# A change to a kernel

A Trainium2 kernel in Tile. Each change is traced through the code before it is run; then its result is given, and at the end why.

## The inputs

From the reference program:

~~~python
D_MODEL = 1024
BATCH = 1
SEQ = 1024
DEPTH = 1
CHUNK = 64
Q_BLOCK = 128
A_HEADS = 8
A_HEAD_DIM = 64
A_WIDTH = A_HEADS * A_HEAD_DIM
IDX_HEADS = 4
IDX_DIM = 64
TOPK_MAX = 256
REL_BUCKETS = 32
REL_MAX_DIST = 128
SSM_GROUPS = 16
SSM_GROUP_CH = 16
SSM_WIDTH = SSM_GROUPS * SSM_GROUP_CH
SSM_STATE = 64
DT_MIN = 0.001
DT_MAX = 0.1
MEM_TOKENS = 256
MEM_HEADS = 4
MEM_HEAD_DIM = 64
MEM_WIDTH = MEM_HEADS * MEM_HEAD_DIM
N_BRANCHES = 3
FFN_DIM = 2816
NORM_EPS = 1e-6
IN_SPLITS = (A_WIDTH, A_HEAD_DIM, A_HEAD_DIM, IDX_HEADS * IDX_DIM, IDX_DIM, IDX_HEADS,
             SSM_WIDTH, MEM_WIDTH, N_BRANCHES * D_MODEL)
W_IN_COLS = (A_WIDTH + 2 * A_HEAD_DIM + IDX_HEADS * IDX_DIM + IDX_DIM + IDX_HEADS
             + SSM_WIDTH + MEM_WIDTH + N_BRANCHES * D_MODEL)
kernel_name = 'hybrid_dsa_s5_memory_macaron_block'
~~~

The reference program's inputs, by name, type and shape:

~~~text
x: float32 [1, 1024, 1024]
mem: float32 [1, 256, 1024]
ffn1_norm: float32 [1, 1024]
ffn1_w_in: float32 [1, 1024, 5632]
ffn1_w_out: float32 [1, 2816, 1024]
mix_norm: float32 [1, 1024]
w_in: float32 [1, 1024, 4548]
a_q_gain: float32 [1, 64]
a_k_gain: float32 [1, 64]
rel_bias: float32 [32, 8]
w_o_a: float32 [1, 512, 1024]
ssm_lambda_re: float32 [1, 16, 64]
ssm_lambda_im: float32 [1, 16, 64]
ssm_log_dt: float32 [1, 16]
ssm_b_re: float32 [1, 16, 64, 16]
ssm_b_im: float32 [1, 16, 64, 16]
ssm_c_re: float32 [1, 16, 16, 64]
ssm_c_im: float32 [1, 16, 16, 64]
ssm_d: float32 [1, 256]
w_glu: float32 [1, 256, 2048]
mem_norm: float32 [1, 1024]
w_mem_kv: float32 [1, 1024, 512]
m_q_gain: float32 [1, 64]
m_k_gain: float32 [1, 64]
w_o_m: float32 [1, 256, 1024]
w_out: float32 [1, 1024, 1024]
ffn2_norm: float32 [1, 1024]
ffn2_w_in: float32 [1, 1024, 5632]
ffn2_w_out: float32 [1, 2816, 1024]
final_norm: float32 [1, 1024]
~~~

## The kernel

This version passes the check below. Parts that the changes do not touch are left out, as marked.

~~~python
from contextlib import ExitStack, contextmanager
import concourse.bass as bass
import concourse.tile as tile
from concourse import mybir
from concourse._compat import with_exitstack
F32 = mybir.dt.float32
F16 = mybir.dt.float16
BF = mybir.dt.bfloat16
I32 = mybir.dt.int32
AF = mybir.ActivationFunctionType
OP = mybir.AluOpType
AX = mybir.AxisListType
PSUM = bass.MemoryType.PSUM
DRAM = bass.MemoryType.DRAM
P = 128
S = 1024
# ... lines 17 to 20 left out
NF = FFN // P
# ... lines 22 to 42 left out
class Engine:
    def __init__(self, model, name, engine):
        self.model, self.name, self.engine = model, name, engine
    def __getattr__(self, op):
        f = getattr(self.engine, op)
        def emit(*a, **k):
            r = f(*a, **k)
            self.model.count(self.name, op, [x for x in list(a) + list(k.values()) if isinstance(x, bass.AP)],
# ... lines 51 to 53 left out
class Model:
# ... lines 55 to 63 left out
    def tile(self, t, bufs):
        ring = self.slots.setdefault(t.tensor.slot_key(), [])
        ring.append(t.tensor.name)
        if len(ring) > bufs:
            self.ring[t.tensor.name] = self.last.get(ring[-bufs - 1], 0.0)
        return t
    def grains(self, ap):
# ... lines 71 to 73 left out
        size, row = mybir.dt.size(ap.dtype), ap.ap[0][0]
        lo = (ap.offset % row if row else ap.offset) * size
        hi = lo + sum((c - 1) * st for st, c in list(ap.ap)[1:]) * size
# ... lines 77 to 94 left out
        at = max([self.t[e]] + [self.ring.get(a.tensor.name, 0.0) for a in outs])
# ... lines 96 to 174 left out
class WBlock:
# ... lines 176 to 178 left out
        self.stage, self.at = 0, 0.0
    def rows_ready(self):
        return all(g.rows is None or g.rows.done for g in self.segs)
# ... lines 182 to 192 left out
    def sumsq(self):
        kb, nc = self.kb, self.kb.nc
        for g in self.segs:
            g.ss = kb.small.tile([P, 3], F32, name="wss", tag="wss", bufs=8)
            if g.rows is not None:
                g.rq = kb.small.tile([P, g.nk], F32, name="wrq", tag="wrq", bufs=4)
                for k in range(g.nk):
                    nc.scalar.activation(kb.junk(g.cols), g.w[:, k], AF.Square, accum_out=g.rq[:, k:k + 1])
                g.nss = 1
            else:
                g.nss = 0
                for c0 in range(0, g.n, S):
                    c1 = min(g.n, c0 + S)
                    nc.scalar.activation(kb.junk(c1 - c0), g.f[:, c0:c1], AF.Square, accum_out=g.ss[:, g.nss:g.nss + 1])
# ... lines 207 to 279 left out
class Rows:
# ... lines 281 to 285 left out
    def put(self, k, src, view=lambda a: a):
# ... lines 287 to 289 left out
        nc.scalar.activation(view(kb.junk(S)), src, AF.Square, accum_out=t[:, 0:1])
# ... lines 291 to 298 left out
class Builder:
# ... lines 300 to 325 left out
    def psum(self, name, mm, ms, lg=0, ao=0):
        with self.tc.tile_pool(name=name, bufs=1, space=PSUM) as self.ps:
            self.n_ps = {"mm": mm, "ms": ms, "lg": lg, "ao": ao}
            yield self.ps
    def bank(self, tag, dt=F32):
        n = self.n_ps[tag]
        return self.nc.tile(self.ps.tile([P, 2048 // mybir.dt.size(dt)], dt, name=tag, tag=tag, bufs=n), n)
    def mm(self):
        return self.bank("mm")
    def ms(self):
        return self.bank("ms")
# ... lines 337 to 353 left out
    def exp(self, out, x, pool, tag):
        nc = self.nc
        sh = list(x.shape)
        t = [pool.tile(sh, F32, name=f"ex{i}", tag=f"ex{i}{tag}") for i in range(3)]
# ... lines 358 to 379 left out
    def load_gains(self, gains):
# ... lines 381 to 383 left out
        for i, g in enumerate(gains):
            nc.sync.dma_start(rows[i * ND:(i + 1) * ND], g.rearrange("o (k p) -> (o k) p", p=P))
        pt = self.ms()
# ... lines 387 to 390 left out
        for i in range(n):
            nc.scalar.activation(self.junk(ND), self.gcol[:, i], AF.Square, scale=32.0, accum_out=ss[:, i:i + 1])
        pt = self.ms()
# ... lines 394 to 402 left out
    def head_gains(self, gq, gk, name):
        nc = self.nc
        r = self.small.tile([P, 2, 64], F32, name="hgr", tag="hgr", bufs=2)
        for i, g in enumerate((gq, gk)):
            nc.scalar.dma_start(r[:, i], g.to_broadcast([P, 64]))
        row = self.const.tile([P, 64], F32, name=name)
# ... lines 409 to 420 left out
    def load_x(self, x, xa, xd, pool):
# ... lines 422 to 428 left out
        for half in range(2):
            v = self.small.tile([P, 4], F32, name="nv", tag="nv", bufs=2)
            y = self.small.tile([P, 4], F32, name="ny", tag="ny", bufs=2)
            for i in range(4):
                nc.scalar.activation(self.junk(D), xt[4 * half + i], AF.Square, accum_out=v[:, i:i + 1])
# ... lines 434 to 442 left out
            for k in range(ND):
                pt = self.bank("lg")
# ... lines 445 to 457 left out
    def rstd_row(self, ss, n_out):
        nc = self.nc
        n = HT // P
        pt = self.ms()
# ... lines 462 to 468 left out
        pr = self.bank("lg")
# ... lines 470 to 490 left out
    def square_add(self, ss, x, first):
        nc = self.nc
        if first:
            nc.scalar.activation(sp(ss), x, AF.Square)
        else:
            sq = self.t2("sq")
            nc.scalar.activation(sp(sq), x, AF.Square)
            nc.vector.tensor_tensor(ss, ss, sq, op=OP.add)
    def matmul3(self, out, w, x, nk, swap=False, ks=None):
        nc = self.nc
        for k in range(nk) if ks is None else ks:
            for i, (a, b) in enumerate(((0, 0), (1, 0), (0, 1)) if swap else ((0, 0), (0, 1), (1, 0))):
# ... lines 503 to 516 left out
    def ffn_in(self, name, pool, a, rows, xa, before=None):
# ... lines 518 to 520 left out
        for i, (f, half) in enumerate(self.head_order(NF)):
# ... lines 522 to 543 left out
    def out_stage(self, blocks, rows, new_xo, xd_in, per, m, done):
# ... lines 545 to 551 left out
        for i, (d, half) in enumerate(order):
# ... lines 553 to 565 left out
            yield from done(d, half, acc, w, xo.pop((d, half)), (k1 - k0) * 0.648)
# ... lines 567 to 576 left out
    def bias_strip(self, rel_bias, pool):
# ... lines 578 to 580 left out
        row = pool.tile([8, 384], F32, name="rbrow")
# ... lines 582 to 587 left out
        pt = self.ms()
# ... lines 589 to 601 left out
        for h in range(0, 8, 2):
# ... lines 603 to 605 left out
            nc.scalar.activation(o, pt, AF.Copy, scale=self.ca[:, 0:1])
# ... lines 607 to 610 left out
        pt = self.ms()
# ... lines 612 to 614 left out
    def key_parts(self, pool, k, n, out, scale=None):
# ... lines 616 to 625 left out
        for j in range(2):
            pt = self.bank("ms", F16)
            for i in range(n):
                nc.tensor.transpose(pt[:, i * P:(i + 1) * P], kh[:, i, j].rearrange("p a d -> p (a d)"), self.ident_h)
            o = out(j)
            src = pt[:, 0:n * P]
            if len(o.shape) > 2:
                src = src.rearrange("p (i h n) -> p i h n", i=2, h=n // 2)
            nc.scalar.activation(o, src, AF.Copy)
            yield None
    def mem_kv(self, pool, mem, w):
        nc = self.nc
        t = pool.tile([P, 2, D], F32, name="mt")
        nc.gpsimd.dma_start(t, mem.rearrange("(i p) d -> p i d", p=P))
        wt = [pool.tile([P, ND, 256], F32, name="mw"), t.rearrange("p i d -> p (i d)").rearrange("p (k c) -> p k c", k=ND)]
        nc.gpsimd.dma_start(wt[0], w[:, 0:256].rearrange("(k p) c -> p k c", p=P))
        ss = self.small.tile([P, 2], F32, name="mss", bufs=1)
        y = self.small.tile([P, 2], F32, name="msy", bufs=1)
        yield "dep"
        for i in range(2):
            nc.scalar.activation(self.junk(D), t[:, i], AF.Square, accum_out=ss[:, i:i + 1])
        nc.vector.tensor_scalar(ss, ss, 1.0 / D, EPS, op0=OP.mult, op1=OP.add)
        self.rsqrt(y, ss, "m")
        for i in range(2):
            nc.vector.tensor_scalar(t[:, i], t[:, i], y[:, i:i + 1], None, op0=OP.mult)
        yield "dep"
        mT = pool.tile([P, ND, 256], F32, name="mT")
        for k in range(0, ND, 2):
            pt = self.ms()
            for j in range(2):
                for i in range(2):
                    nc.tensor.transpose(pt[:, (2 * j + i) * P:(2 * j + i + 1) * P],
                                        t[:, i, (k + j) * P:(k + j + 1) * P], self.ident)
            for j in range(2):
                nc.scalar.activation(mT[:, k + j], pt[:, j * 256:(j + 1) * 256], AF.Copy,
                                     scale=self.gcol[:, 4, k + j:k + j + 1])
            yield None
        nc.gpsimd.dma_start(wt[1], w[:, 256:512].rearrange("(k p) c -> p k c", p=P))
        yield "dep"
        kt = pool.tile([P, 2, 4, 64], F32, name="mkt")
        mk = pool.tile([P, 2, 4, 2, P], F16, name="mkp")
        mv = pool.tile([P, 2, 256], F32, name="mvp")
        self.mk = self.dram.tile([P, 2, 4, 2, P], F16, name="mk")
        self.mv = self.dram.tile([P, 2, 256], F32, name="mv")
        for j in range(2):
            for i in range(2):
                pt = self.ms()
                for k in range(ND):
                    nc.tensor.matmul(pt[:, 0:256], mT[:, k, i * P:(i + 1) * P], wt[j][:, k], start=k == 0, stop=k == ND - 1)
                o = kt[:, i].rearrange("p h d -> p (h d)") if j == 0 else mv[:, i]
                nc.scalar.activation(o, pt[:, 0:256], AF.Copy)
                yield None
            if j == 0:
                sq = pool.tile([P, 8, 64], F32, name="msq")
                k8 = kt.rearrange("p i h d -> p (i h) d")
                self.head_norm(k8, 8, sq)
                nc.vector.tensor_tensor(k8, k8, self.ggm[:, None, :].to_broadcast([P, 8, 64]), op=OP.mult)
                yield "dep"
                yield from self.key_parts(pool, k8, 8, lambda p: mk[:, p].rearrange("p h i n -> p i h n"))
                nc.gpsimd.dma_start(self.mk, mk)
        nc.gpsimd.dma_start(self.mv, mv)
        sv = self.small.tile([P, 1], F32, name="msv", bufs=1)
        nc.scalar.activation(self.junk(HT), mv.rearrange("p i c -> p (i c)"), AF.Square, accum_out=sv)
        yield "dep"
        self.cross_pow2(sv, 1, self.mvs)
        nc.vector.tensor_scalar(self.mvs[:, 2:3], self.mvs[:, 0:1], INV_MUL, None, op0=OP.mult)
        yield None
    def s5_load(self, pool, lam_re, lam_im, log_dt, b_re, b_im, c_re, c_im, d):
        nc = self.nc
        NQ, C = 8, 16
        tile_ = lambda n, sh: pool.tile(sh, F32, name="p" + n)
        rows, ldt, d_t = tile_("rows", [16, P]), tile_("ldt", [8, 2]), tile_("d", [16, 16])
        bs = [tile_(f"b{i}", [P, NQ, C]) for i in range(2)]
        cs_in = [tile_(f"ci{i}", [P, P]) for i in range(2)]
        nc.gpsimd.dma_start(rows[0:8], lam_re.rearrange("(q r) p -> q (r p)", r=2))
        nc.gpsimd.dma_start(rows[8:16], lam_im.rearrange("(q r) p -> q (r p)", r=2))
        nc.gpsimd.dma_start(ldt, log_dt.rearrange("(q r) -> q r", r=2))
        for i, (b, c) in enumerate(((b_re, c_re), (b_im, c_im))):
            nc.gpsimd.dma_start(bs[i], b.rearrange("(q r) p c -> (r p) q c", r=2))
            for r in range(2):
                nc.gpsimd.dma_start(cs_in[i][:, r * 64:(r + 1) * 64], c.rearrange("(q r) c p -> r q c p", r=2)[r])
        nc.gpsimd.dma_start(d_t, d.rearrange("(g c) -> g c", c=16))
        self.s5_in = rows, ldt, bs, cs_in, d_t
    def s5_params(self, pool):
# ... lines 710 to 722 stand in the diff
        nc.vector.tensor_copy(dt8, dte[:, :, None].to_broadcast([8, 2, 64]))
        yield "dep"
        pt = self.ms()
        nc.tensor.transpose(pt[:, 0:16], rows, self.ident[:16, :16])
        nc.tensor.transpose(pt[:, 16:24], dt8.rearrange("q r p -> q (r p)"), self.ident[:8, :8])
        lam = tile_("lam", [P, 3, NQ])
        nc.vector.tensor_copy(lam.rearrange("p a q -> p (a q)"), pt[:, 0:24])
        lr, li, dt = lam[:, 0], lam[:, 1], lam[:, 2]
        pt = self.ms()
        for i in range(2):
            nc.tensor.transpose(pt[:, i * P:(i + 1) * P], cs_in[i], self.ident)
        nc.tensor.transpose(pt[0:16, 2 * P:2 * P + 16], d_t, self.ident[:16, :16])
        cs = [tile_(f"c{i}", [P, NQ, C]) for i in range(2)]
        for i in range(2):
            nc.vector.tensor_copy(cs[i].rearrange("p q c -> p (q c)"), pt[:, i * P:(i + 1) * P])
        dT = tile_("dT", [16, 16])
        nc.vector.tensor_copy(dT, pt[0:16, 2 * P:2 * P + 16])
        yield "dve"
        s8 = lambda n: tile_(n, [P, NQ])
        x, mag, th, k = s8("x"), s8("mag"), s8("th"), s8("k")
        self.mul(x, lr, dt)
        self.exp(mag, x, pool, "b")
        self.mul(th, li, dt)
        nc.vector.tensor_scalar(k, th, 0.15915494309189535, MAGIC, op0=OP.mult, op1=OP.add)
        nc.vector.tensor_scalar(k, k, -MAGIC, None, op0=OP.add)
        for c in TWO_PI:
            nc.vector.scalar_tensor_tensor(th, k, -c, th, op0=OP.mult, op1=OP.add)
        nc.vector.tensor_scalar(th, th, -PI, PI, op0=OP.max, op1=OP.min)
        yield "dve"
        E = tile_("e", [P, 2, NQ])
        cth, sth = E[:, 0], E[:, 1]
        nc.scalar.activation(sth, th, AF.Sin)
        nc.scalar.activation(cth, th, AF.Sin, scale=0.5)
        self.mul(cth, cth, cth)
        nc.vector.tensor_scalar(cth, cth, -2.0, 1.0, op0=OP.mult, op1=OP.add)
        PW = tile_("pw", [P, L + 1, 2, NQ])
        nc.vector.memset(PW[:, 0, 0], 1.0)
        nc.vector.memset(PW[:, 0, 1], 0.0)
        self.mul(PW[:, 1, 0], mag, cth)
        self.mul(PW[:, 1, 1], mag, sth)
        t = tile_("t8", [P, 4, NQ])
        for n in (1, 2, 4):
            w = [PW[:, n:n + 1, j].to_broadcast([P, n, NQ]) for j in range(2)]
            a = [PW[:, 1:n + 1, j] for j in range(2)]
            self.cmul([PW[:, n + 1:2 * n + 1, j] for j in range(2)], w, a, t[:, 0:n])
        yield "dve"
        den, a1, f0, f1, u = s8("den"), s8("a1"), s8("f0"), s8("f1"), s8("u")
        self.mul(den, lr, lr)
        self.mul(u, li, li)
        nc.vector.tensor_tensor(den, den, u, op=OP.add)
        nc.vector.reciprocal(den, den)
        ar, ai = PW[:, 1, 0], PW[:, 1, 1]
        nc.vector.tensor_scalar(a1, ar, -1.0, None, op0=OP.add)
        self.mul(f0, a1, lr)
        self.mul(u, ai, li)
        nc.vector.tensor_tensor(f0, f0, u, op=OP.add)
        self.mul(f0, f0, den)
        self.mul(f1, ai, lr)
        self.mul(u, a1, li)
        nc.vector.tensor_tensor(f1, f1, u, op=OP.subtract)
        self.mul(f1, f1, den)
        bb = [tile_(f"bb{i}", [P, NQ, C]) for i in range(2)]
        big = [tile_(f"big{i}", [P, NQ, P]) for i in range(2)]
        tb = tile_("bigt", [P, NQ, P])
        bc = lambda a: a[:, :, None].to_broadcast([P, NQ, C])
        self.cmul(bb, [bc(f0), bc(f1)], bs, tb[:, :, 0:C])
        yield "dve"
        v = lambda a, n: a[:, :, n * C:(n + 1) * C]
        for n in range(L):
            w = [bc(PW[:, n, j]) for j in range(2)]
            self.cmul([v(b, n) for b in big], w, bb, v(tb, n))
            yield "dve"
        cn = tile_("cn", [P, NQ, C])
        nc.vector.tensor_scalar(cn, cs[1], -1.0, None, op0=OP.mult)
        yield "dep"
        for q in range(0, NQ, 2):
            pt = self.ms()
            for j in range(2):
                for i in range(2):
# ... lines 802 to 808 stand in the diff
        for r in range(2):
            rs = slice(r * 64, (r + 1) * 64)
            pt = self.ms()
            for q in range(NQ):
                o = pt[:, q * C:(q + 1) * C]
                nc.tensor.matmul(o, big[0][rs, q], cs[0][rs, q], start=True, stop=False)
                nc.tensor.matmul(o, big[1][rs, q], cn[rs, q], start=False, stop=True)
            nc.vector.tensor_copy(mr[:, r], pt[:, 0:P].rearrange("p (q c) -> p q c", c=C))
        dd = tile_("dd", [16, 16, C])
        nc.vector.tensor_tensor(dd, self.ident[:16, None, :16].to_broadcast([16, 16, C]),
# ... lines 819 to 825 stand in the diff
            self.cmul([v(b, n) for b in big], w, cs, v(tb, n))
# ... lines 827 to 833 stand in the diff
            self.mul(u, e[0], e[0])
            self.mul(u2, e[1], e[1])
            nc.vector.tensor_tensor(u, u, u2, op=OP.add)
            nc.vector.tensor_scalar(u, u, -0.5, 1.5, op0=OP.mult, op1=OP.add)
            self.mul(e[0], e[0], u)
            self.mul(e[1], e[1], u)
        e = [cth, sth]
        sq = [s8("sq0"), s8("sq1")]
        for i in range(3):
            self.mul(mag, mag, mag)
        for i in range(3):
            self.cmul(sq, e, e, u)
            unit(sq)
            e, sq = sq, e
        yield "dve"
        tab = [tile_(f"tab{i}", [P, NQ, P]) for i in range(2)]
        nc.vector.memset(tab[0][:, :, 0:1], 1.0)
        nc.vector.memset(tab[1][:, :, 0:1], 0.0)
        n = 1
        while n < P:
            w = [a[:, :, None].to_broadcast([P, NQ, n]) for a in e]
            self.cmul([a[:, :, n:2 * n] for a in tab], w, [a[:, :, 0:n] for a in tab], tb[:, :, 0:n])
            n *= 2
            if n < P:
                self.cmul(sq, e, e, u)
                unit(sq)
                e, sq = sq, e
            yield "dve"
        big0 = big[0]
        self.mul(tb, tab[0], tab[0])
        self.mul(big0, tab[1], tab[1])
        nc.vector.tensor_tensor(tb, tb, big0, op=OP.add)
        nc.vector.tensor_scalar(tb, tb, -0.5, 1.5, op0=OP.mult, op1=OP.add)
# ... lines 867 to 876 stand in the diff
        nc.scalar.activation(sq, x, AF.Square)
        v = self.small.tile([P, n], F32, name="hv", tag="hv", bufs=2)
        y = self.small.tile([P, n], F32, name="hy", tag="hy", bufs=2)
        nc.vector.tensor_reduce(v, sq, axis=AX.X, op=OP.add)
        nc.vector.tensor_scalar(v, v, 1.0 / 64, EPS, op0=OP.mult, op1=OP.add)
        self.rsqrt(y, v, "h")
        nc.vector.tensor_tensor(x, x, y[:, :, None].to_broadcast([P, n, 64]), op=OP.mult)
    def query_turn(self, xh, out):
        nc = self.nc
        for i0 in range(0, xh.shape[1], 8):
            pt = self.bank("ms", F16)
            for i in range(8):
                nc.tensor.transpose(pt[:, i * P:(i + 1) * P], xh[:, i0 + i].rearrange("p a d -> p (a d)"), self.ident_h)
            nc.scalar.activation(out(i0), pt.rearrange("p (t h n) -> p t h n", t=2, h=4), AF.Copy)
            yield None
    def tok_unit(self, w, n, tok):
        self.stream.begin(w)
        o = self.mm()
        for k0 in range(0, ND, 4):
            self.matmul3(o[:, 0:n], tok, lambda i, k: w.hl[:, i, k, 0:n], ND, swap=True, ks=range(k0, k0 + 4))
            if k0 == 0:
                yield None
        self.stream.end(w)
        return o
    def feat_unit(self, w, c0, hv, half):
        self.stream.begin(w)
        o = self.mm()
        for k0 in range(0, ND, 4):
            self.matmul3(o, lambda i, k: w.hl[:, i, k, c0:c0 + P], lambda i, k: hv[:, k, i, half * HT:(half + 1) * HT], ND,
                         ks=range(k0, k0 + 4))
            if k0 == 0:
                yield None
        self.stream.end(w)
        return o
    def idx_main(self, w, hv):
        nc = self.nc
        for half in range(2):
            yield f"h2.{half}"
            xh = self.hp.tile([P, 16, 2, 64], F16, name="xh", tag="xh", bufs=2)
            self.qh[half] = xh
            for i in range(4):
                t = 4 * half + i
                o = yield from self.tok_unit(w, 324, lambda j, k: hv[:, k, j, t * P:(t + 1) * P])
                ss = self.small.tile([P, 3], F32, name="qss", tag="qss", bufs=2)
                nc.scalar.activation(self.junk(256), o[:, 0:256], AF.Square, accum_out=ss[:, 0:1])
                self.pow2(ss[:, 0:1], ss[:, 1:2], ss[:, 2:3])
                nc.vector.tensor_scalar(self.wi[:, 1, t], ss[:, 1:2].to_broadcast([P, 4]), INV_MUL / 16, w.inv,
                                        op0=OP.mult, op1=OP.mult)
                x = xh[:, 4 * i:4 * i + 4]
                ov = o[:, 0:256].rearrange("p (h d) -> p h d", h=4)
                nc.scalar.activation(x[:, :, 0], ov, AF.Copy, scale=ss[:, 2:3])
                nc.vector.scalar_tensor_tensor(x[:, :, 1], ov, ss[:, 2:3], x[:, :, 0], op0=OP.mult, op1=OP.subtract)
                nc.scalar.activation(self.kf[:, t], o[:, 256:320], AF.Copy)
                nc.scalar.activation(self.junk(64), o[:, 256:320], AF.Square, accum_out=self.kss[:, t:t + 1])
                nc.scalar.activation(self.wi[:, 0, t], o[:, 320:324], AF.Copy, scale=w.inv)
                if t % 2:
                    self.sched.fire(f"qi{t // 2}")
                if t == 7:
                    self.sched.fire("ki")
                yield None
    def idx_side(self, pool, w):
        nc = self.nc
        qT = pool.tile([P, 8, 4, P], F16, name="qiT")
        kT = pool.tile([P, 2, S], F16, name="kiT")
        for j in range(4):
            yield f"qi{j}"
            x = self.qh[j // 2][:, 8 * (j % 2):8 * (j % 2) + 8]
            yield from self.query_turn(x, lambda i: qT[:, 2 * j:2 * j + 2])
        self.sched.fire("qt")
        yield "ki"
        sc = self.small.tile([P, 3], F32, name="ksc", bufs=1)
        self.cross_pow2(self.kss, 8, sc)
        nc.vector.tensor_scalar(sc[:, 2:3], sc[:, 0:1], INV_MUL, w.inv, op0=OP.mult, op1=OP.mult)
        nc.vector.scalar_tensor_tensor(self.wi[:, 0], self.wi[:, 0], sc[:, 2:3], self.wi[:, 1], op0=OP.mult, op1=OP.mult)
        yield "dep"
        yield from self.key_parts(pool, self.kf, 8, lambda p: kT[:, p], scale=sc[:, 1:2])
        yield "dep"
        for b in TOPK_ORDER:
            W = P * (b + 1)
            wk = self.wk[b]
            for c0 in range(0, W, HT):
                c1 = min(W, c0 + HT)
                n = c1 - c0
                for h in range(4):
                    pt = self.bank("lg")
# ... lines 962 to 976 left out
    def bit_step(self, thr, k, up, d):
# ... lines 978 to 984 left out
        old = self.bit30.to_broadcast(list(thr.shape)) if k is None else thr
        nc.vector.tensor_tensor(thr, old, d, op=OP.bitwise_xor)
    def topk_act(self):
# ... lines 988 to 993 left out
        for i, b in enumerate(blocks):
# ... lines 995 to 997 left out
        for k in [None] + list(range(30, -1, -1)):
            for i, b in enumerate(blocks):
# ... lines 1000 to 1010 left out
        nc.vector.tensor_copy(lo, d)
        nc.vector.tensor_scalar(e, hi, 32768.0, 2.0, op0=OP.is_ge, op1=OP.mult)
        nc.vector.scalar_tensor_tensor(lo, lo, -1.0, e, op0=OP.add, op1=OP.add)
        nc.vector.tensor_scalar(e, lo, 0.0, None, op0=OP.is_lt)
        nc.vector.scalar_tensor_tensor(e, lo, 65536.0, e, op0=OP.is_ge, op1=OP.subtract)
        nc.vector.tensor_tensor(hi, hi, e, op=OP.add)
        nc.vector.scalar_tensor_tensor(lo, e, -65536.0, lo, op0=OP.mult, op1=OP.add)
        nc.vector.tensor_copy(d, hi)
        nc.vector.tensor_scalar(d, d, 16, None, op0=OP.logical_shift_left)
        nc.vector.tensor_copy(low, lo)
        nc.vector.tensor_tensor(low, low, d, op=OP.bitwise_or)
        yield "dve"
        for i, b in enumerate(blocks):
            nc.vector.tensor_scalar(self.pick[:, 0:P * (b + 1)], self.wk[b], tf[:, i:i + 1], 0.0, op0=OP.is_ge, op1=OP.add,
                                    accum_out=acc[:, i:i + 1])
            yield "dve"
        nc.vector.tensor_scalar(d, acc, float(TOPK), -1.0, op0=OP.is_ge, op1=OP.mult)
        nc.vector.tensor_tensor(thr, thr, low, op=OP.bitwise_xor)
        nc.vector.tensor_tensor(thr, thr, d, op=OP.bitwise_and)
        nc.vector.tensor_tensor(thr, thr, low, op=OP.bitwise_xor)
        for i, b in enumerate(blocks):
            yield from self.topk_mask(b, tf[:, i:i + 1])
    def topk_dve(self):
        nc = self.nc
        thr, cnt, u, d = {}, {}, {}, {}
        for b in TOPK_DVE:
            thr[b], d[b] = (self.mx.tile([P, 1], I32, name=f"k{x}{b}") for x in "td")
            cnt[b], u[b] = (self.mx.tile([P, 1], F32, name=f"k{x}{b}") for x in "cu")
            nc.vector.memset(thr[b].bitcast(F32), 0.0)
        def count(b, k):
            nc.vector.tensor_scalar(self.pick[:, 0:P * (b + 1)], self.wk[b], thr[b].bitcast(F32), 0.0,
                                    op0=OP.is_ge if k is None else OP.is_gt, op1=OP.add, accum_out=cnt[b])
        def move(b, k):
            nc.vector.tensor_scalar(u[b], cnt[b], float(TOPK), None, op0=OP.is_ge)
            self.bit_step(thr[b], k, u[b], d[b])
        last = None
        for k in [None] + list(range(30, -1, -1)):
            for b in TOPK_DVE:
                if k is None:
                    yield f"score{b}"
                count(b, k)
                if last is not None:
                    move(*last)
                last = b, k
                yield "dve"
        move(*last)
        for b in TOPK_DVE:
            yield from self.topk_mask(b, thr[b].bitcast(F32))
    def topk_mask(self, b, t):
        nc = self.nc
        W = P * (b + 1)
        x, eq, rank = self.wk[b], self.pick[:, 0:W], self.rank[:, 0:W]
        n = self.small.tile([P, 1], F32, name="ngt", tag="ngt", bufs=2)
        nc.vector.tensor_scalar(eq, x, t, 0.0, op0=OP.is_gt, op1=OP.add, accum_out=n)
        yield "dve"
        nc.vector.tensor_scalar(eq, x, t, None, op0=OP.is_equal)
        nc.vector.tensor_scalar(n, n, -1.0, float(TOPK), op0=OP.mult, op1=OP.add)
        yield "dve"
        nc.vector.tensor_tensor_scan(rank, eq, eq, 0.0, op0=OP.add, op1=OP.max)
        yield "dve"
        nc.vector.scalar_tensor_tensor(eq, rank, n, eq, op0=OP.is_le, op1=OP.mult)
        yield "dve"
        nc.vector.scalar_tensor_tensor(eq, x, t, eq, op0=OP.is_gt, op1=OP.add)
        yield "dve"
        self.masks[b] = x.bitcast(BF)[:, 0:W]
        nc.vector.tensor_scalar(self.masks[b], eq, 0.0, NEG, op0=OP.is_equal, op1=OP.mult)
        self.sched.fire(f"mask{b}")
        yield "dve"
    def s5_main(self, w, hv):
        nc = self.nc
        h5 = hv.rearrange("p k j (n s) -> p k j s n", s=8)
        for j in range(8):
            o = yield from self.tok_unit(w, 256, lambda i, k: h5[:, k, i, j])
            nc.scalar.activation(self.us[:, :, 7 - j], o[:, 0:256].rearrange("p (g c) -> p g c", c=16), AF.Copy,
                                 scale=w.inv)
            if j == 7:
                self.sched.fire("u")
            yield None
    def s5_side(self, pool, rows):
        nc = self.nc
# ... lines 1091 to 1105 stand in the diff
            for f in range(2):
                e4 = 2 * e + f
# ... lines 1108 to 1119 stand in the diff
                    nc.tensor.transpose(pt[:, g * P:(g + 1) * P], us[:, g].rearrange("p j c -> p (j c)"), self.ident)
                nc.scalar.activation(ut.rearrange("p g n -> p (g n)"), pt, AF.Copy)
                yield "dep"
                W = self.bank("lg").rearrange("p (i q n) -> p i q n", i=2, q=2)
                for q in range(2):
                    for i in range(2):
                        for r in range(2):
                            rs = slice(r * 64, r * 64 + 64)
                            nc.tensor.matmul(W[rs, i, q], bat[:, q, i, rs], ut[:, 2 * q + r], start=True, stop=True)
                v = [t4("v0", 2, P), t4("v1", 2, P)]
                z = t4("z", 2, 2, P)
                z = [z[:, 0], z[:, 1]]
                tt = t4("tt", 2, P)
                W = [W[:, 0], W[:, 1]]
                tbl = [tb[:, :, 0], tb[:, :, 1]]
# ... lines 1135 to 1141 stand in the diff
                sh = lambda a: [b[:, :, 0:P - 1] for b in a]
                self.cmul([a[:, :, 1:P] for a in v], sh(z), sh(tbl), tt[:, :, 0:P - 1])
                yield "dep"
                pt = self.bank("lg")
                for q in range(2):
                    for r in range(2):
# ... lines 1148 to 1156 stand in the diff
                nc.vector.tensor_tensor(g1, g1, pt, op=OP.mult)
                nc.scalar.activation(g1, g1, AF.Tanh, scale=GELU_B)
                ys = us.rearrange("p g j c -> p (g j c)").rearrange("p (i g c) -> p g i c", i=8, g=4)
                v4 = lambda a: a.rearrange("p (g i c) -> p g i c", g=4, i=8)
                nc.vector.scalar_tensor_tensor(g1, g1, 1.0, pt, op0=OP.add, op1=OP.mult)
                nc.scalar.activation(ys, v4(g1), AF.Copy)
                yield "dep"
            yt = t4("yt", S)
            yv = yt.rearrange("p (n s) -> p s n", s=8)
            for i0 in range(0, 8, 4):
                pt = self.ms()
                for i in range(4):
                    for f in range(2):
                        ys = self.us[:, 8 * e + 4 * f:8 * e + 4 * f + 4].rearrange("p g j c -> p (g j c)")
                        nc.tensor.matmul(pt[64 * f:64 * f + 64, i * P:(i + 1) * P], ys[:, (i0 + i) * 64:(i0 + i + 1) * 64],
                                         self.ident, start=True, stop=True)
                nc.scalar.activation(yv[:, i0:i0 + 4], pt.rearrange("p (s n) -> p s n", s=4), AF.Copy)
                yield None
            rows.put(e, yt)
            yield None
        self.sched.fire("y")
    def heads_main(self, w, hv, nh, name, v=None):
        nc = self.nc
        for half in range(2):
            self.hq.append((name, half))
            if nh > 1 and len([a for a in self.hq if a[0] != "kv"]) > 2:
                a = [a for a in self.hq if a[0] != "kv"][-3]
                yield "n{}.{}".format(*a)
            x = self.hp.tile([P, 4 * nh, 64], F32, name="hx", tag=f"hx{nh}", bufs=2)
            self.hx[name, half] = x
            for i in range(4):
                t = 4 * half + i
                o = yield from self.tok_unit(w, P if v is not None else 256, lambda j, k: hv[:, k, j, t * P:(t + 1) * P])
                nc.scalar.activation(x[:, i * nh:(i + 1) * nh].rearrange("p h d -> p (h d)"), o[:, 0:nh * 64],
                                     AF.Copy, scale=w.inv)
                if v is not None:
                    nc.scalar.activation(v[:, t], o[:, 64:P], AF.Copy, scale=w.inv)
                    nc.scalar.activation(self.junk(64), v[:, t], AF.Square, accum_out=self.vss[:, t:t + 1])
                if i == 3:
                    self.sched.fire(f"{name}.{half}")
                yield None
    def heads_side(self, kT, outs):
        nc = self.nc
        for half in range(2):
            yield f"kv.{half}"
            x = self.hx.pop(("kv", half))
            self.head_norm(x, 4, self.hp.tile([P, 4, 64], F32, name="ksq", tag="ksq"))
            nc.vector.tensor_tensor(x, x, self.gga[:, None, :].to_broadcast([P, 4, 64]), op=OP.mult)
            yield "dep"
            yield from self.key_parts(self.hp, x, 4, lambda p: kT[:, p, half * HT:(half + 1) * HT])
        self.cross_pow2(self.vss, 8, self.vs)
        nc.vector.tensor_scalar(self.vs[:, 2:3], self.vs[:, 0:1], INV_MUL, None, op0=OP.mult)
        self.sched.fire("kv")
        yield "qt"
        for name, out in outs:
            for half in range(2):
                yield f"{name}.{half}"
                x = self.hx.pop((name, half))
                xh = self.hp.tile([P, 16, 2, 64], F16, name="xh", tag="xh", bufs=2)
                self.head_norm(x, 16, xh.rearrange("p n j d -> p (n j d)").bitcast(F32).rearrange("p (n d) -> p n d", d=64))
                yield "dep"
                nc.scalar.activation(xh[:, :, 0], x, AF.Copy)
                nc.vector.tensor_tensor(xh[:, :, 1], x, xh[:, :, 0], op=OP.subtract)
                self.sched.fire(f"n{name}.{half}")
                yield "dep"
                yield from self.query_turn(xh, lambda i: out(half, i // 4))
            self.sched.fire(name)
            yield None
    def out_parts(self, pool, o, nh, z, scale):
        nc = self.nc
        nc.vector.reciprocal(z, z)
        nc.vector.tensor_scalar(z, z, scale, None, op0=OP.mult)
        on = self.t2("on")[:, 0:nh * 64].rearrange("p (h d) -> p h d", h=nh)
        oh = pool.tile([P, 2, nh, 64], F16, name="oh", tag="oh")
        nc.vector.tensor_tensor(on, o.rearrange("p (h d) -> p h d", h=nh), z[:, :, None].to_broadcast([P, nh, 64]),
                                op=OP.mult)
        nc.scalar.activation(oh[:, 0], on, AF.Copy)
        nc.vector.tensor_tensor(oh[:, 1], on, oh[:, 0], op=OP.subtract)
        return oh
    def out_turn(self, oh, dst):
        nc = self.nc
        n = oh.shape[2]
        pt = self.bank("ms", F16)
        for j in range(n // 2):
            for i in range(2):
                nc.tensor.transpose(pt[:, (2 * j + i) * P:(2 * j + i + 1) * P],
                                    oh[:, i, 2 * j:2 * j + 2].rearrange("p h d -> p (h d)"), self.ident_h)
        nc.scalar.activation(dst.rearrange("p a n -> p (a n)"), pt[:, 0:n * P], AF.Copy)
    def mem_attention(self, pool, qT):
# ... lines 1246 to 1252 left out
        def logits(t):
            sm = self.small.tile([P, 2, 4], F32, name="msm", tag="msm", bufs=4)
            pe = pool.tile([P, 4, 256], F32, name="mp", tag="mp", bufs=2)
            for j in range(2):
                lg = self.bank("lg")
                for r in range(2):
                    h = 2 * j + r
                    for p in range(2):
                        nc.tensor.matmul(lg[:, r * 256:(r + 1) * 256], qT[:, t, h],
                                         mk[:, p, h].rearrange("p i n -> p (i n)"), start=p == 0, stop=p == 1)
                hs = slice(2 * j, 2 * j + 2)
                nc.vector.tensor_reduce(sm[:, 0, hs], lg.rearrange("p (r n) -> p r n", r=2), axis=AX.X, op=OP.max)
                nc.vector.tensor_scalar(sm[:, 0, hs], sm[:, 0, hs], self.cm[:, 2:3], None, op0=OP.mult)
                for r in range(2):
                    h = 2 * j + r
                    nc.scalar.activation(pe[:, h], lg[:, r * 256:(r + 1) * 256], AF.Exp, bias=sm[:, 0, h:h + 1],
# ... lines 1269 to 1281 left out
        def mix(t):
            pT, sm = st[t]
            o = self.bank("ao")[:, 0:256]
# ... lines 1285 to 1290 left out
        for i in range(n + 3):
# ... lines 1292 to 1300 left out
            if i >= 3:
                self.out_turn(st.pop(i - 3), qT[:, i - 3])
        self.sched.fire("om")
        yield None
    def attention(self, pool, qT, kT, v):
# ... lines 1306 to 1312 left out
        def logits(b, h):
# ... lines 1314 to 1325 left out
            for pieces in banks:
                lg = self.bank("lg")
                lgs.append(lg)
                for c0, c1, k0 in pieces:
                    o, m = lg[:, c0 % HT:c0 % HT + c1 - c0], c1 - c0
# ... lines 1331 to 1338 left out
            for j, (c0, c1) in enumerate(((256, min(512, W)), (512, W))):
# ... lines 1340 to 1344 left out
            if W > 256:
                c = 2 if W > 512 else 1
                nc.vector.tensor_scalar(sm[:, 3:4], sm[:, 0:1], sm[:, c:c + 1], self.ca[:, 2:3], op0=OP.max, op1=OP.mult)
            else:
                nc.vector.tensor_scalar(sm[:, 3:4], sm[:, 0:1], self.ca[:, 2:3], None, op0=OP.mult)
            nc.scalar.activation(pe[:, 0:W], pe[:, 0:W], AF.Exp, bias=sm[:, 3:4], scale=self.ca[:, 1:2],
# ... lines 1351 to 1363 left out
        def mix(b, h):
            pT = st.pop((b, h))
            if h == 0:
                st["o"] = self.bank("ao")
# ... lines 1368 to 1370 left out
            if h == 7:
                z = zs.pop(b)
                st["oh"] = b, self.out_parts(pool, o, 8, z, self.vs[:, 1:2])
        n = len(todo)
        for i in range(n + 3):
# ... lines 1376 to 1384 left out
            if "oh" in st:
                b, oh = st.pop("oh")
# ... lines 1387 to 1394 left out
    def mixer_blocks(self, w_in, w_glu, w_o_a, w_o_m, w_out, gi):
        base = self.ginv[:, gi:gi + 1]
        col = lambda c0, c1, uses, mul=1.0: WBlock(self, [Seg([(0, w_in[:, c0:c1])], ND, c1 - c0, mul=mul, base=base)], uses)
        w = dict(qi=WBlock(self, [Seg([(0, w_in[:, 640:964])], ND, 324, base=base)], 8),
# ... lines 1399 to 1416 left out
    def mixer(self, w, xa, ss, xd_in, xd_out):
# ... lines 1418 to 1439 left out
        def side():
            with tc.tile_pool(name="ix", bufs=1) as pool:
                self.kf = pool.tile([P, 8, 64], F32, name="kf")
                yield from self.idx_side(pool, w["qi"])
            with tc.tile_pool(name="ma", bufs=1) as pool:
# ... lines 1445 to 1447 left out
            with tc.tile_pool(name="s5", bufs=1) as pool:
# ... lines 1449 to 1454 left out
            with tc.tile_pool(name="at", bufs=1) as pool:
# ... lines 1456 to 1490 left out
        for d in range(ND):
# ... lines 1492 to 1500 left out
            for half in range(2):
# ... lines 1502 to 1509 left out
                if d < 4:
                    t1, t2 = tl.pop(2 * d + half)
# ... lines 1512 to 1550 left out
        for n in range(2 * ND):
# ... lines 1552 to 1559 left out
            t0, mt = ml.pop((d, half)), ml[d]
# ... lines 1561 to 1570 left out
    def final(self, xa, ss, gb, out):
# ... lines 1572 to 1574 left out
        def turn(d, half, xn):
            pt = self.bank("lg")
# ... lines 1577 to 1591 left out
        def done(d, half, acc, w, xo, pe):
            if late:
                turn(*late.pop())
# ... lines 1595 to 1599 left out
        def rest():
            turn(*late.pop())
        return done, rest
@with_exitstack
def tile_hybrid_block(ctx, tc, x, mem, ffn1_norm, ffn1_w_in, ffn1_w_out, mix_norm, w_in, a_q_gain, a_k_gain, rel_bias,
# ... lines 1605 to 1621 left out
    kb.gga, kb.ca = kb.head_gains(a_q_gain, a_k_gain, "ga")
    kb.ggm, kb.cm = kb.head_gains(m_q_gain, m_k_gain, "gm")
    g1, g2 = Rows(kb, NF, "G"), Rows(kb, NF, "H")
    a1, b1 = kb.ffn_blocks(ffn1_w_in[0], ffn1_w_out[0], 0, g1)
# ... lines 1626 to 1629 left out
    pa = st.enter_context(tc.tile_pool(name="g1", bufs=1))
    g1.pool = pa
    def setup():
        with tc.tile_pool(name="ld", bufs=1) as pool:
            yield from kb.load_x(x[0], xa, xd[0], pool)
        with tc.tile_pool(name="si", bufs=1) as pool:
            kb.s5_load(pool, ssm_lambda_re[0], ssm_lambda_im[0], ssm_log_dt[0], ssm_b_re[0], ssm_b_im[0], ssm_c_re[0],
                       ssm_c_im[0], ssm_d[0])
            with tc.tile_pool(name="sv", bufs=1) as pool:
                yield from kb.mem_kv(pool, mem[0], w_mem_kv[0])
            with tc.tile_pool(name="su", bufs=1) as pool:
                yield from kb.bias_strip(rel_bias, pool)
            with tc.tile_pool(name="sw", bufs=1) as pool:
# ... lines 1643 to 1645 left out
    def before(f):
        if f == 12 and g1.pool is pa:
            yield "setup"
            g1.pool = st.enter_context(tc.tile_pool(name="g2", bufs=1))
    def main():
        yield from kb.ffn_in("1", pa, a1, g1, xa, before)
# ... lines 1652 to 1654 left out
        yield from kb.out_stage(b1, g1, xo, xd[0], 1, 2, kb.keep_x("2", xa, ss, xd[1]))
        st.close()
        yield from kb.mixer(mw, xa, ss, xd[1], xd[2])
        with tc.tile_pool(name="g3", bufs=1) as pool:
# ... lines 1659 to 1674 left out
def kernel(**inputs):
# ... lines 1676 to 1686 left out
    for i, (shape, dtype) in enumerate(_OUTS):
# ... lines 1688 to 1694 left out
~~~

## The check

Each version is built for the chip and then run in the instruction-level simulator with its race detector on. The run must end, and the outputs must be finite and agree with the reference within bounds. A version can fail by a data race, a semaphore race, a deadlock, NaN or inf, wrong values, a read of memory that it has not written, or a refusal by the build. The simulator fills memory that was never written with NaN and refuses most reads of bytes that still belong to an earlier tile. Tile gives a tile its slot at its first write; tiles of one tag take their slots in the order in which the code first writes them, while other ready work may be reordered; a deadlock over slots is found when the kernel is built. The race detector takes semaphore waits and drains, with what follows from them, as order. Queue order serves between TensorE's matmuls and transposes, except in the row-tile case below; on another engine it does not order a compute instruction's write after an earlier compute instruction's read, whatever the distance. It also counts as data races, when nothing orders them, two engines on one PSUM bank and 32-partition quadrant, reads included; two matmuls from different row tiles of one tiling mode into one bank and quadrant; and two Pool instructions in which different Q7 cores both read or both write the same 16 partitions, the cores being counted from each operand's start partition. A wait on an engine's compute instruction covers its earlier compute instructions. Most reads of SBUF or PSUM bytes last written under another tensor's name are refused, padding included.

## Change 1, to the kernel above

~~~diff
--- before.py
+++ after.py
@@ -710,13 +710,16 @@
         nc = self.nc
         NQ, L, C = 8, 8, 16
         dr = lambda n, sh: self.dram.tile(sh, F32, name="s5" + n)
-        self.s5 = dict(bat=dr("bat", [P, NQ, 2, P]), ca=dr("ca", [P, NQ, 2, P]), tb=dr("tb", [P, NQ, 2, P]),
-                       cf=dr("cf", [P, NQ, P]), m=dr("m", [16, 16, 15, 16]))
+        self.s5 = dr("t", [P, 4, 18 * P])
+        part = lambda i0, n: self.s5[:, :, i0 * P:(i0 + n) * P]
+        four = lambda i0: part(i0, 4).rearrange("p e (q i n) -> p e q i n", q=2, i=2)
+        bat_d, tb_d, ca_d, cf_d = four(0), four(4), four(14), part(8, 2).rearrange("p e (q n) -> p e q n", q=2)
+        m_d = dr("m", [16, 16, 15, 16])
         tile_ = lambda n, sh, dt=F32: pool.tile(sh, dt, name="p" + n, tag="p" + n)
         rows, ldt, bs, cs_in, d_t = self.s5_in
         zero = tile_("zero", [P, 480])
         nc.gpsimd.memset(zero, 0.0)
-        nc.gpsimd.dma_start(self.s5["m"].rearrange("g c k d -> (g c k d)").rearrange("(p n) -> p n", p=P), zero)
+        nc.gpsimd.dma_start(m_d.rearrange("g c k d -> (g c k d)").rearrange("(p n) -> p n", p=P), zero)
         dte = tile_("dte", [8, 2])
         self.exp(dte, ldt, pool, "a")
         dt8 = tile_("dt8", [8, 2, 64])
@@ -802,7 +805,7 @@
                     nc.tensor.transpose(pt[:, (2 * j + i) * P:(2 * j + i + 1) * P], big[i][:, q + j], self.ident)
             o = self.t2("bo")
             nc.scalar.activation(o, pt, AF.Copy)
-            nc.gpsimd.dma_start(self.s5["bat"][:, q:q + 2].rearrange("p q i n -> p (q i n)"), o)
+            nc.gpsimd.dma_start(bat_d[:, q // 2].rearrange("p q i n -> p (q i n)"), o)
             yield None
         m = tile_("m", [P, 16, C])
         mr = m.rearrange("p (q r) c -> p r q c", r=2)
@@ -819,7 +822,7 @@
                                 dT[:, :, None].to_broadcast([16, 16, C]), op=OP.mult)
         nc.vector.tensor_tensor(m[:16], m[:16], dd, op=OP.add)
         for kk in range(L):
-            nc.gpsimd.dma_start(self.s5["m"][:, :, 7 + kk, :].rearrange("g c d -> c g d"), m[kk * C:(kk + 1) * C])
+            nc.gpsimd.dma_start(m_d[:, :, 7 + kk, :].rearrange("g c d -> c g d"), m[kk * C:(kk + 1) * C])
         yield "dve"
         for n in range(L):
             w = [bc(PW[:, n + 1, j]) for j in range(2)]
@@ -827,7 +830,7 @@
             yield "dve"
         nc.vector.tensor_scalar(big[1], big[1], -1.0, None, op0=OP.mult)
         for i in range(2):
-            nc.gpsimd.dma_start(self.s5["ca"][:, :, i], big[i])
+            nc.gpsimd.dma_start(ca_d[:, :, :, i], big[i].rearrange("p (e q) n -> p e q n", q=2))
         yield "dve"
         u2 = s8("u2")
         def unit(e):
@@ -867,10 +870,15 @@
         yield "dve"
         for i in range(2):
             self.mul(tab[i], tab[i], tb)
-            nc.gpsimd.dma_start(self.s5["tb"][:, :, i], tab[i])
+            nc.gpsimd.dma_start(tb_d[:, :, :, i], tab[i].rearrange("p (e q) n -> p e q n", q=2))
         nc.vector.tensor_copy(big0, mag[:, :, None].to_broadcast([P, NQ, P]))
         nc.vector.memset(big0[:, :, 0:1], 0.0)
-        nc.gpsimd.dma_start(self.s5["cf"], big0)
+        nc.gpsimd.dma_start(cf_d, big0.rearrange("p (e q) n -> p e q n", q=2))
+        t_d = part(10, 4).rearrange("p e (g n) -> p e g n", g=4)
+        for k in range(L):
+            for e in range(4):
+                nc.gpsimd.dma_start(t_d[k * C:(k + 1) * C, e],
+                                    m_d[4 * e:4 * e + 4, :, k:k + L, :].rearrange("g c k d -> c g (k d)"))
         yield "dve"
     def head_norm(self, x, n, sq):
         nc = self.nc
@@ -1091,15 +1099,8 @@
         t4 = lambda n, *sh: pool.tile([P] + list(sh), F32, name=n, tag=n)
         tabs = {}
         def fetch(e4):
-            t5 = lambda n, *sh: pool.tile([P] + list(sh), F32, name=n, tag=n, bufs=2)
-            bat, tb, cf, T = tabs[e4] = t5("bat", 2, 2, P), t5("tb", 2, 2, P), t5("cf", 2, P), t5("T", 4, P)
-            qs = slice(2 * e4, 2 * e4 + 2)
-            nc.gpsimd.dma_start(bat, self.s5["bat"][:, qs])
-            nc.gpsimd.dma_start(tb, self.s5["tb"][:, qs])
-            nc.gpsimd.dma_start(cf, self.s5["cf"][:, qs])
-            for k in range(8):
-                nc.gpsimd.dma_start(T[k * 16:(k + 1) * 16],
-                                    self.s5["m"][4 * e4:4 * e4 + 4, :, k:k + 8, :].rearrange("g c k d -> c g (k d)"))
+            t = tabs[e4] = pool.tile([P, 18 * P], F32, name="tabs", tag="tabs", bufs=2)
+            nc.gpsimd.dma_start(t, self.s5[:, e4])
         fetch(0)
         yield "u"
         for e in range(2):
@@ -1108,12 +1109,10 @@
                 us = self.us[:, 4 * e4:4 * e4 + 4]
                 if e4 < 3:
                     fetch(e4 + 1)
-                bat, tb, cf, T = tabs.pop(e4)
-                ca = t4("ca", 2, 2, 2, P)
-                nc.gpsimd.memset(ca, 0.0)
-                for r in range(2):
-                    rs = slice(r * 64, r * 64 + 64)
-                    nc.gpsimd.dma_start(ca[rs, :, :, r], self.s5["ca"][rs, 2 * e4:2 * e4 + 2])
+                t = tabs.pop(e4)
+                four = lambda i0: t[:, i0 * P:(i0 + 4) * P].rearrange("p (q i n) -> p q i n", q=2, i=2)
+                bat, tb, ca = four(0), four(4), four(14)
+                cf, T = t[:, 8 * P:10 * P], t[:, 10 * P:14 * P].rearrange("p (g n) -> p g n", g=4)
                 ut = t4("ut", 4, P)
                 pt = self.ms()
                 for g in range(4):
@@ -1135,7 +1134,7 @@
                 self.cmul(v, W, tbl, tt, conj=True)
                 fl = lambda a: a.rearrange("p q n -> p (q n)")
                 for i in range(2):
-                    nc.vector.tensor_tensor_scan(fl(z[i]), fl(cf), fl(v[i]), 0.0, op0=OP.mult, op1=OP.add)
+                    nc.vector.tensor_tensor_scan(fl(z[i]), cf, fl(v[i]), 0.0, op0=OP.mult, op1=OP.add)
                 yield "dve"
                 for i in range(2):
                     nc.vector.memset(v[i][:, :, 0:1], 0.0)
@@ -1148,9 +1147,11 @@
                         nc.tensor.matmul(pt[:, (2 * q + r) * P:(2 * q + r + 1) * P], ut[:, 2 * q + r], T[:, 2 * q + r],
                                          start=q == 0 and r == 0, stop=False)
                 for q in range(2):
-                    for i in range(2):
-                        nc.tensor.matmul(pt[:, 2 * q * P:(2 * q + 2) * P], v[i][:, q],
-                                         ca[:, q, i].rearrange("p r n -> p (r n)"), start=False, stop=q == 1 and i == 1)
+                    for r in range(2):
+                        rs = slice(r * 64, r * 64 + 64)
+                        for i in range(2):
+                            nc.tensor.matmul(pt[:, (2 * q + r) * P:(2 * q + r + 1) * P], v[i][rs, q], ca[rs, q, i],
+                                             start=False, stop=q == 1 and r == 1 and i == 1)
                 g1 = t4("z", 2, 2, P).rearrange("p i q n -> p (i q n)")
                 nc.scalar.activation(g1, pt, AF.Square)
                 nc.vector.tensor_scalar(g1, g1, GELU_A, 1.0, op0=OP.mult, op1=OP.add)
~~~

### Trace

1. The hunks, in order.
- Hunk 710: the dict of DRAM tensors becomes one DRAM tile `self.s5` of shape [P, 4, 18·P]. Its views in blocks of 128 columns are `bat_d` 0–3, `tb_d` 4–7, `cf_d` 8–9 and `ca_d` 14–17. `m_d` stays a separate [16,16,15,16] tensor, zeroed from `zero`.
- Hunk 802: the `bat` store goes to `bat_d[:, q // 2]`.
- Hunk 819: the `m` stores go to `m_d`, with the same indices.
- Hunk 827: `big[i]` goes to `ca_d[:, :, :, i]`.
- Hunk 867: `tab[i]` goes to `tb_d`, `big0` to `cf_d`; 32 new DRAM-to-DRAM DMAs fill `t_d`, blocks 10–13, from `m_d`.
- Hunk 1091: `fetch` becomes one DMA into tag `tabs`, [P, 2304] fp32, bufs 2.
- Hunk 1108: the zero-padded `ca` tile, its memset and two DMAs go; `bat`, `tb`, `cf`, `T`, `ca` become views of `t`.
- Hunk 1135: the scan takes the flat `cf`.
- Hunk 1148: four 128-row matmuls into the `lg` bank `pt` become eight 64-row matmuls on slices `rs`.

2. Is every byte of `self.s5[:, e4]` written before the fetch reads it?
- `bat_d`: q = 0, 2, 4, 6 gives e = 0..3, each 512 columns from `o`, in the order (q i n) of the transposes `(2 * j + i)`.
- `tb_d`, `ca_d`: i = 0, 1 each cover e 0..3, q 0..1, 128 columns. The split `(e q)` with q=2 sends old index 2·e4+q to (e4, q), which is the old slice `qs`.
- `cf_d`: columns 1024–1279 for all e.
- `t_d`: k = 0 writes rows 0–15, k = 3 rows 48–63, k = 7 rows 112–127, each for e 0..3 and 4×128 columns, 1280–1791.
The blocks 4+4+2+4+4 add to 18, and all are written under the one name `s5t`. No unwritten column reaches `tabs`.

3. Are the new DRAM-to-DRAM copies legal and ordered? For k = 7 the source is `k:k + L` = 7:15 of a dim of 15, in bounds. The source is [16, 4, 128] after `c g (k d)`, and so is `t_d[k * C:(k + 1) * C, e]`. Both sides are fp32 and GpSimd issues a plain copy. `m_d` is written by the zero DMA (3840·16 = 128·480 elements) and then by the stores at `7 + kk`. The Trainium skill, DMA: Bandwidth & Descriptors, warns that a shared queue does not order a DMA after the one that wrote its source; a completion wait does. `m_d` and `self.s5` are pool tiles, so Tile tracks the read after write and emits that wait. The order rests on the tile dependency.

4. Slots of `tabs`. `fetch(0)` takes slot 0. Trip e4 = 0 calls `fetch(1)`, slot 1. Trip e4 = 1 calls `fetch(2)`, which needs slot 0; its last readers are the matmuls of trip 0, all issued earlier. Trip e4 = 3 fetches nothing. Two tiles are live at most, so no cycle forms. Space per partition: old (4+4+2+4)·512·2 = 14336 bytes plus `ca` 4096 = 18432; new 18·512·2 = 18432 bytes. The total is unchanged.

5. What goes with the removed block? The memset of `ca` and its two DMAs carried waits only on the tile `ca`. That tile is gone, and the matmuls now wait on the fetch of `t`. The scan operand `t[:, 8 * P:10 * P]` is [128, 256] in (q n) order, as `fl(cf)` was, and starts at partition 0 like `v[i]`.

6. Values of the new matmuls. The old form contracted 128 rows of `v[i][:, q]` with a block-diagonal `ca`: rows 0–63 fed columns of r = 0, rows 64–127 those of r = 1. The new form contracts `v[i][rs, q]` [64, 128] with `ca[rs, q, i]` [64, 128] into column block 2q+r, which is the same sum. The single `start=q == 0 and r == 0` clears the bank's bits; the four `T` matmuls overwrite blocks 0–3 on 128 partitions and set the bits, and the new ones add. Both operands start at the same partition, 0 or 64, which is a legal tile position. Executed one after another, the numbers would match.

7. Where do the eight matmuls land? `pt = self.bank("lg")` is [128, 512] fp32, one 2 KiB bank. The stationary operand has 128 columns, so each output covers partitions 0–127, all four quadrants. By hand:
- q=0, r=0, i=0,1: rows 0–63, columns 0–127.
- q=0, r=1, i=0,1: rows 64–127, columns 128–255.
- q=1, r=0: rows 0–63, columns 256–383.
- q=1, r=1: rows 64–127, columns 384–511.
The operands' start partition picks the row tile, so r = 0 and r = 1 are different row tiles of one 64-row tiling mode, back to back on TensorE.

8. Does anything order (q=0, r=0, i=1) before (q=0, r=1, i=0)? The Trainium skill, PSUM — Partial Sum Buffer, states that different row tiles may not use the same bank at once, that software must synchronise them, and that two such writes into one bank and quadrant collide. Disjoint columns do not help. The check's rule agrees: queue order serves between TensorE instructions except across row tiles. Tile gives two TensorE instructions queue order only. Between the two matmuls stands no instruction of another engine. The waits on `v[0]`, `v[1]` from VectorE and on `t` from the DMA concern events before both, so none follows from the completion of the first. The next access to `pt`, `nc.scalar.activation(g1, pt, AF.Square)`, comes after all eight. The pair is unordered on trip e4 = 0.

9. Does the unchanged code contain the same pattern? In `s5_params` the loop over `r` with `big[0][rs, q]` takes `pt = self.ms()` inside the loop, one PSUM tile per row tile. The `W[rs, i, q]` matmuls use `bat[:, q, i, rs]`, full 128 rows, with outputs in different quadrants: column tiles. The `pt[64 * f:64 * f + 64, ...]` matmuls are column tiles as well. Only the new loop puts two row tiles into one bank and quadrant; the zero-padded `ca` was what avoided it.

10. Weighing. Coverage, bounds, slots, space and values close in steps 2 to 6. The finding of steps 7 and 8 is independent of the schedule: matmuls from rows 0–63 and rows 64–127 write the same `lg` bank on all quadrants with only queue order between them. It arises in `s5_side`, after the new DMAs of `s5_params`, which hold. The forecast is a data race reported at the second row tile's first matmul into `pt` on trip e4 = 0.

Verdict before the run: it fails with a data race (chance of passing: 5 in 100).

### Result

The version failed with a data race.

~~~text
PsumBankConflict: PSUM bank conflict (core 0): PE WRITE(lg_10268) and the earlier PE WRITE(lg_10268) both use PSUM bank 3, partitions 0-31, and nothing orders them: the earlier instruction is PE instruction #10671 and engine PE is only synchronized with PE instructions through #10593. PSUM collision: two Tensor Engine matmuls from different row tiles (stationary operands at SBUF partitions 0 and 64, tiling mode 64x128) write the same PSUM bank quadrant (partitions 0-127 and 0-127) without ordering. The PE array runs different row tiles of one tiling mode concurrently; on trn2 this is NRT error 1004 (PSUM_COLLISION) at 4 or more fp32 columns per matmul and silently wrong sums at 1-2 columns.
Prior Instruction I-10274 :  PE Matmult wait:S[DVE_49]>=1878 out=[dt.float32@lg_10268_set:[[512, 128], [1, 128]]] in=[dt.float32@tabs_9619_set+1920:[[2304, 64], [1, 128]], dt.float32@v1_10193_set:[[256, 64], [1, 128]]] start_tensor_calc=False stop_tensor_calc=False tile_size=(64, 128) tile_position=(0, 0) 
Current Instruction I-10275 :  PE Matmult out=[dt.float32@lg_10268_set+128:[[512, 128], [1, 128]]] in=[dt.float32@tabs_9619_set+149248:[[2304, 64], [1, 128]], dt.float32@v0_10192_set+16384:[[256, 64], [1, 128]]] start_tensor_calc=False stop_tensor_calc=False tile_size=(64, 128) tile_position=(64, 0) 
~~~

## Trying a fix

Steps 7 and 8 found it: I-10274 is `v[1][rs, q]` at q=0, r=0 (tile position 0), and I-10275 is `v[0][rs, q]` at r=1 (position 64). Both write `lg_10268`, bank 3. A cross-engine dependency must separate the row tiles; splitting the existing Square supplies one.

~~~diff
--- before.py
+++ after.py
@@ -1147,12 +1147,13 @@
                         nc.tensor.matmul(pt[:, (2 * q + r) * P:(2 * q + r + 1) * P], ut[:, 2 * q + r], T[:, 2 * q + r],
                                          start=q == 0 and r == 0, stop=False)
-                for q in range(2):
-                    for r in range(2):
-                        rs = slice(r * 64, r * 64 + 64)
+                g1 = t4("z", 2, 2, P).rearrange("p i q n -> p (i q n)")
+                qr = lambda a: a.rearrange("p (q r n) -> p q r n", q=2, r=2)
+                for r in range(2):
+                    rs = slice(r * 64, r * 64 + 64)
+                    for q in range(2):
                         for i in range(2):
                             nc.tensor.matmul(pt[:, (2 * q + r) * P:(2 * q + r + 1) * P], v[i][rs, q], ca[rs, q, i],
                                              start=False, stop=q == 1 and r == 1 and i == 1)
-                g1 = t4("z", 2, 2, P).rearrange("p i q n -> p (i q n)")
-                nc.scalar.activation(g1, pt, AF.Square)
+                    nc.scalar.activation(qr(g1)[:, :, r], qr(pt)[:, :, r], AF.Square)
                 nc.vector.tensor_scalar(g1, g1, GELU_A, 1.0, op0=OP.mult, op1=OP.add)
                 nc.vector.tensor_tensor(g1, g1, pt, op=OP.mult)
~~~

The r=0 Square waits for its four matmuls, and the r=1 matmuls wait for that read because Tile serializes two engines on one bank. The written bits survive the read, both halves of `g1` are filled, and no tile or byte is added. The risks are a mid-group read while stop is still open, and a dependency that rests on the bank rule, since the columns are disjoint. The remaining values and coverage held in steps 2 to 6. Chance of passing: 86 in 100.

The patched version stopped with an error in the simulator.

~~~text
RuntimeError: Attempt to read from psum tensor lg_10268 but that data is in the middle of an accumulation group. 
~~~

### A second try, on top of the first

The first try's cause stands, but its patch fell short: the run ended on a read of `lg_10268` in an open accumulation group. The first `T` matmul opens that group with `start=q == 0 and r == 0`, and only the r=1, q=1, i=1 matmul carries `stop`. The new r=0 Square reads between them, which the simulator refuses. A stop before it would leave the r=1 matmuls adding after a closed group, so a repair does better to give each row tile its own bank and complete group. Per r that takes two `T` matmuls and four 64-row ones, on 256 columns, with stop at q=1, i=1. The activation then runs on that half, so each bank is consumed before the next group needs its slot. `g1` halves lie in `z[:, r]`, and the store to `us` picks blocks 2q+r.

~~~diff
--- before.py
+++ after.py
@@ -1142,25 +1142,24 @@
                 self.cmul([a[:, :, 1:P] for a in v], sh(z), sh(tbl), tt[:, :, 0:P - 1])
                 yield "dep"
-                pt = self.bank("lg")
-                for q in range(2):
-                    for r in range(2):
-                        nc.tensor.matmul(pt[:, (2 * q + r) * P:(2 * q + r + 1) * P], ut[:, 2 * q + r], T[:, 2 * q + r],
-                                         start=q == 0 and r == 0, stop=False)
-                g1 = t4("z", 2, 2, P).rearrange("p i q n -> p (i q n)")
-                qr = lambda a: a.rearrange("p (q r n) -> p q r n", q=2, r=2)
+                gz = t4("z", 2, 2, P)
+                ys = us.rearrange("p g j c -> p (g j c)").rearrange("p (i q r c) -> p r q i c", i=8, q=2, r=2)
+                v4 = lambda a: a.rearrange("p (q i c) -> p q i c", q=2, i=8)
                 for r in range(2):
                     rs = slice(r * 64, r * 64 + 64)
+                    pt = self.bank("lg")[:, 0:2 * P]
+                    for q in range(2):
+                        nc.tensor.matmul(pt[:, q * P:(q + 1) * P], ut[:, 2 * q + r], T[:, 2 * q + r],
+                                         start=q == 0, stop=False)
                     for q in range(2):
                         for i in range(2):
-                            nc.tensor.matmul(pt[:, (2 * q + r) * P:(2 * q + r + 1) * P], v[i][rs, q], ca[rs, q, i],
-                                             start=False, stop=q == 1 and r == 1 and i == 1)
-                    nc.scalar.activation(qr(g1)[:, :, r], qr(pt)[:, :, r], AF.Square)
-                nc.vector.tensor_scalar(g1, g1, GELU_A, 1.0, op0=OP.mult, op1=OP.add)
-                nc.vector.tensor_tensor(g1, g1, pt, op=OP.mult)
-                nc.scalar.activation(g1, g1, AF.Tanh, scale=GELU_B)
-                ys = us.rearrange("p g j c -> p (g j c)").rearrange("p (i g c) -> p g i c", i=8, g=4)
-                v4 = lambda a: a.rearrange("p (g i c) -> p g i c", g=4, i=8)
-                nc.vector.scalar_tensor_tensor(g1, g1, 1.0, pt, op0=OP.add, op1=OP.mult)
-                nc.scalar.activation(ys, v4(g1), AF.Copy)
+                            nc.tensor.matmul(pt[:, q * P:(q + 1) * P], v[i][rs, q], ca[rs, q, i],
+                                             start=False, stop=q == 1 and i == 1)
+                    g1 = gz[:, r].rearrange("p q n -> p (q n)")
+                    nc.scalar.activation(g1, pt, AF.Square)
+                    nc.vector.tensor_scalar(g1, g1, GELU_A, 1.0, op0=OP.mult, op1=OP.add)
+                    nc.vector.tensor_tensor(g1, g1, pt, op=OP.mult)
+                    nc.scalar.activation(g1, g1, AF.Tanh, scale=GELU_B)
+                    nc.vector.scalar_tensor_tensor(g1, g1, 1.0, pt, op0=OP.add, op1=OP.mult)
+                    nc.scalar.activation(ys[:, r], v4(g1), AF.Copy)
                 yield "dep"
             yt = t4("yt", S)
~~~

Each `lg` tile now sees one 64-row tile position besides its full-row `T` matmuls, and every read follows its stop. One bank is live per r, so even one slot would not deadlock. Both `g1` halves fit the old `z` tile, and the transposes have read `us` before `ys[:, r]` overwrites it. The block index 2q+r is kept. The remaining risks are the five-axis view of `us` and an effect of the doubled ring use on emission elsewhere. Chance of passing: 87 in 100.

The patched version passed the check.

The run confirms that separate `lg` tiles per r, each with its own stop, clear both refusals; the patched version was not run on a chip. The patch cures the fault. It keeps the `tabs` fetch and the 64-row matmuls, but gives up each 512-column step for two 256-column ones. The first try's "must separate the row tiles" is false: separate banks need no cross-engine dependency. No other printed place needs mending. No hunk was tested alone.

## Why change 1 failed

The rule that decides the case is in the first message and in the Trainium skill, PSUM — Partial Sum Buffer: different row tiles may not write one bank at once, and software must order them. The old code avoided this with full 128-row matmuls on the zero-padded `ca`.

The first try brought a second refusal with it: the simulator did not let the r=0 Square read data of `lg_10268` that was in the middle of an accumulation group. The same skill page says that hardware allows a synchronised read of a partial sum, so that refusal alone shows no harm on a chip.

A chip would likely be harmed by the row tiles' shared bank (not run): message and skill page give error 1004 at 4 or more fp32 columns, and these matmuls write 128.

The trace in hindsight. The forecast was right, and steps 7 and 8 decided it. One clause of step 5 is false: the two removed DMAs into `ca` also read the DRAM tile `self.s5["ca"]`, so their waits were not on the tile `ca` alone; this does not bear on the result. The message does not print the trip, so e4 = 0 in steps 8 and 10 is likely rather than shown. The claim of step 9 that only the new loop puts two row tiles into one bank rested partly on lines that are left out; the patched version, which changes only this block, bears it out for the simulator. The patched version keeps the `s5_params` hunks and the `tabs` fetch, so its pass supports what steps 2 to 4 conclude of them, together and for the simulator only.

To carry over. When a zero-padded 128-row matmul is replaced by 64-row matmuls on partition slices 0 and 64, check whether the two row tiles write the same PSUM bank and quadrant; disjoint columns and TensorE queue order do not separate them, a PSUM tile per row tile does, and so does a wait that follows from the first row tile's completion. For matmuls issued as these are, the simulator also asks for a stop in an accumulation group before that group's data is read.
